# A change to a kernel

A Trainium2 kernel in raw Bass. Each change is traced through the code before it is run; then its result is given, and at the end why.

## The inputs

From the reference program:

~~~python
D_MODEL = 2048
BATCH = 1
SEQ = 256
DEPTH = 1
DEC_BATCH = 8
DEC_SEQ = 4
PAST_LEN = 2048
PAGE_SIZE = 128
RW_HEAD = 64
RW_WIDTH = D_MODEL // 2
RW_HEADS = RW_WIDTH // RW_HEAD
RW_DECAY_RANK = 64
RW_ICLR_RANK = 64
RW_COLS = 3 * RW_WIDTH + RW_DECAY_RANK + RW_ICLR_RANK
RW_SPLITS = (RW_WIDTH, 2 * RW_WIDTH, 3 * RW_WIDTH, 3 * RW_WIDTH + RW_DECAY_RANK)
GN_EPS = 64e-5
ML_HEADS = 4
ML_V_WIDTH = D_MODEL // 2
ML_QK_WIDTH = ML_V_WIDTH // 2
ML_DV = ML_V_WIDTH // ML_HEADS
ML_DQK = ML_QK_WIDTH // ML_HEADS
ML_CHUNK = 64
ML_COLS = 2 * ML_QK_WIDTH + 2 * ML_V_WIDTH + 2 * ML_HEADS
ML_SPLITS = (ML_QK_WIDTH, 2 * ML_QK_WIDTH, 2 * ML_QK_WIDTH + ML_V_WIDTH,
             2 * ML_QK_WIDTH + 2 * ML_V_WIDTH, 2 * ML_QK_WIDTH + 2 * ML_V_WIDTH + ML_HEADS)
POOL_WIDTH = D_MODEL // 2
POOL_WINDOWS = (2, 4, 8, 16)
POOL_GROUPS = len(POOL_WINDOWS)
POOL_GW = POOL_WIDTH // POOL_GROUPS
POOL_BUF = max(POOL_WINDOWS) - 1
N_BRANCH = 3
GATE_COLS = N_BRANCH * D_MODEL
~~~

## The kernel

This version passes the check below. Parts that the changes do not touch are left out, as marked.

~~~python
from contextlib import ExitStack
import numpy as np
import concourse.bass as bass
from concourse import mybir
F32 = mybir.dt.float32
F32R = mybir.dt.float32r
ALU = mybir.AluOpType
ACT = mybir.ActivationFunctionType
AX = mybir.AxisListType
P = 128
D = 2048
KD = D // P
NPR = 256
NB, NL = 8, 4
NSM = NB * NL
T = NPR + NSM
HALF = D // 2
KH = HALF // P
RWT = 25
XW = 1 + NPR + NB * (1 + NL)
# ... lines 21 to 28 left out
FRONT = 11504
GATE_SLOT, UP_SLOT, OUT_SLOT = (1, 0), (2, 3), (1, 2, 0)
NE = 32
SLOT = 4096
# ... lines 33 to 53 stand in the diff
    c["run_rw"] = np.tile(~(first_ml | (col == P)), (P, 1))
    c["run_ml"] = np.tile(~first_ml, (P, 1))
    c["restart"] = np.tile(np.where(first_ml, -1e30, 0.0), (P, 1))
    c["head_row"] = (s == (np.arange(MLH * P) // P)[None, :])
    c["inv_count"] = np.tile(np.concatenate([1.0 / np.minimum(w, np.arange(16) + 1) for w in WINDOWS]), (P, 1))
    c["slot_id"] = np.tile(np.arange(NE), (P, 1))
    c["expert_id"] = np.tile(np.arange(NE), (P, 1))
    at, o = {}, 0
    for n, a in c.items():
        at[n] = (o, o + a.shape[1])
        o += a.shape[1]
    return np.concatenate([a.astype(np.float32) for a in c.values()], 1), at
# ... lines 66 to 73 left out
class Steps:
    def __init__(self, ctx, nc, name, steps):
        self.sem = ctx.enter_context(nc.semaphore(name))
        self.steps = list(steps)
        assert len(set(self.steps)) == len(self.steps)
        self.place = {s: n + 1 for n, s in enumerate(self.steps)}
        self.n = len(self.steps)
        self.next = 0
        self.lap = 0
    def at(self, step, i=0):
        return (i + self.lap) * self.n + self.place[step]
    def done(self, ins, step):
        assert self.steps[self.next % self.n] == step, (step, self.steps[self.next % self.n])
        self.next += 1
        ins.then_inc(self.sem, 1)
    def left_out(self, eng, step, i, count=1):
        assert self.steps[self.next % self.n] == step
        eng.wait_ge(self.sem, self.at(step, i) - 1)
        self.next += count
        eng.sem_inc(self.sem, count)
NPAST = RWT * NB + KH * NB * BUF
def program(nc, A, O):
    with ExitStack() as ctx:
        at = {}
        def sb(name, shape, c=ctx):
            at[name] = -(-nc.sbuf_base // 32) * 32
            return c.enter_context(nc.sbuf_tensor(name, shape, F32))
# ... lines 101 to 104 left out
        def sem(name, c=ctx):
            return c.enter_context(nc.semaphore(name))
# ... lines 107 to 110 left out
        mrg = sb("mrg", [P, KD, T])
        ps = ctx.enter_context(nc.psum_tensor("ps", [P, 8, 512], F32))
        def K(name, rows=P, a=0, b=None, base=0):
            lo, hi = CONST_AT[name]
            return const[base:base + rows, lo + a:(hi if b is None else lo + b)]
        def par(name, i=0):
            if isinstance(i, int):
                return param[:, PARAM_AT[name] + i:PARAM_AT[name] + i + 1]
            return param[:, bass.ds(i + PARAM_AT[name], 1)]
# ... lines 120 to 126 left out
        with ExitStack() as mix:
            rwx = sb("rwx", [P, RWT, XW], mix)
# ... lines 129 to 145 left out
def stage_front(nc, ctx0, A, O, env):
    ring, xn, mrg, ps, const, param, K, par, rwx, o_ml, o_pool, rounded, placed = (
        env[k] for k in "ring xn mrg ps const param K par rwx o_ml o_pool rounded placed".split())
    with ExitStack() as ctx:
        sem = lambda n: ctx.enter_context(nc.semaphore(n))
        H = range(MLH)
# ... lines 152 to 199 left out
        turned = [f"vt{c}{e}" for e in range(2) for c in range(3)]
        pe_steps, dve_steps, act_steps, pool_steps = ["fg", "gt"] + heads("pool") + turned, [], [], []
        dve_steps = ["fx", "ig", "mn", "lf", "bcum", "g", "gmax", "M", "m", "wd", "wl"]
        act_steps = ["abs", "exp", "ln", "emt", "wprev", "ws", "gt"] + heads("pool") + turned
# ... lines 204 to 214 left out
        g_ = Steps(ctx, nc, "f_pool", pool_steps + ["pout", "ktm0", "ktm1", "gain", "y0", "o0", "ktm2", "y1", "o1", "ktm3", "y2", "o2", "y3"])
# ... lines 216 to 296 left out
        def _(pe):
            mm, ident = nc.tensor.matmul, K("ident")
            def tile(t):
                if t:
                    pe.wait_ge(w_high, t + 1)
                if t >= POOL_TILES:
                    pe.wait_ge(evac, t - 1 if t >= POOL_TILES + 2 else bank(t) + 1)
                o = ps[:, bank(t), 0:T]
                for k in range(KD):
                    if t == 0:
                        pe.wait_ge(*((first_high, k // 4 + 1) if k < 12 else (w_high, 1)))
                        pe.wait_ge(x_high, k + 1)
                        pe.wait_ge(x_rest, k + 1)
                    mm(o, high[:, t % 2, k, :], x_h[:, k, :], start=(k == 0), stop=False)
                    ins = mm(o, high[:, t % 2, k, :], x_l[:, k, :], start=False, stop=False)
                ins.then_inc(high_used, 1)
                pe.wait_ge(w_low, t + 1)
                for k in range(KD):
                    ins = mm(o, w_rest[:, t % SLOTS, k, :], x_h[:, k, :], start=False, stop=(k == KD - 1))
                ins.then_inc(tile_done, 1)
# ... lines 317 to 357 left out
            def numerators(h):
# ... lines 359 to 365 left out
                w0, w1, wsm = wts[:, 0:NPR], wts[:, NPR:384], wts[0:NSM, 384:416]
# ... lines 367 to 559 left out
        def _(dve):
            ts, tt, stt = nc.vector.tensor_scalar, nc.vector.tensor_tensor, nc.vector.scalar_tensor_tensor
            def rest(t):
                dve.wait_ge(w_high, t + 1)
                tt(w_rest[:, t % SLOTS, :, :], raw[:, t % SLOTS, :, :], high[:, t % 2, :, :], ALU.subtract).then_inc(w_low, 1)
# ... lines 565 to 576 left out
            def step(t):
# ... lines 578 to 614 left out
            def weights(h):
# ... lines 616 to 631 left out
                if h:
                    dve.wait_ge(g_.sem, g_.at(f"ktm{h - 1}"))
# ... lines 634 to 668 left out
            for k in range(KD):
                dve.wait_ge(x_high, k + 1)
                stt(out=x_l[:, k, :], in0=x[:, k, :], scalar=par("g_mix", k), in1=x_h[:, k, :], op0=ALU.mult,
                    op1=ALU.subtract).then_inc(x_rest, 1)
# ... lines 673 to 678 left out
            ts(rstd[:, :], ps[:, 7, 0:T], 1.0 / D, RMS_EPS, ALU.mult, ALU.add).then_inc(variance, 1)
# ... lines 680 to 716 left out
            dve.wait_ge(g_.sem, g_.at(f"y{MLH - 1}"))
# ... lines 718 to 720 left out
        def _(pool):
            tt, ts = nc.gpsimd.tensor_tensor, nc.gpsimd.tensor_scalar
# ... lines 723 to 734 left out
            for h in H:
                src = poolx[:, 2 * h:2 * h + 2, :]
                for i in range(h + 1):
                    o, s = win[i % 2], 1 << i
                    if i:
                        pool.wait_ge(g_.sem, g_.at(f"add{h}{i - 1}"))
                    elif h:
                        pool.wait_ge(g_.sem, g_.at(f"d{h - 1}"))
# ... lines 743 to 745 left out
                pool.wait_ge(g_.sem, g_.at(f"add{h}{h}"))
# ... lines 747 to 753 left out
                pool.wait_ge(g_.sem, g_.at(f"mean{h}"))
                inv = K("inv_count")[:, 16 * h:16 * h + 16]
                g_.done(tt(d[:, :, 0:16], src[:, :, BUF:BUF + 16], inv.unsqueeze(1).to_broadcast([P, 2, 16]), ALU.mult), f"first{h}")
                pool.wait_ge(g_.sem, g_.at(f"first{h}"))
# ... lines 758 to 779 left out
            def finished(h):
                pool.wait_ge(g_.sem, g_.at(f"y{h}"))
# ... lines 782 to 789 left out
            pool.wait_ge(g_.sem, g_.at("gain"))
# ... lines 791 to 796 left out
def stage_rwkv(nc, ctx0, A, O, env):
    ring, xn, mrg, ps, const, param, K, par, rwx, o_ml, o_pool, rounded, placed = (
        env[k] for k in "ring xn mrg ps const param K par rwx o_ml o_pool rounded placed".split())
    with ExitStack() as ctx:
        sem = lambda n: ctx.enter_context(nc.semaphore(n))
        sb = lambda n, s: ctx.enter_context(nc.sbuf_tensor(n, s, F32))
        H = range(2)
        f = sb("f", [P, 11, T])
        r, k, v_, kk, sg, csm, a_, er, ek, ekap, rkk = (f[:, j, :] for j in range(11))
        kr, kb = sb("kr", [P, 2, T]), sb("kb", [P, 2, T])
# ... lines 807 to 813 stand in the diff
        su, st_, sz = (sb(n, [NSM, 2, NSM]) for n in ("su", "st_", "sz"))
        sxm = sb("sxm", [NSM, 2, 2, NSM])
        sts = sb("sts", [P, NB, 64])
        vx, nx = sb("vx", [NSM, NB, P]), sb("nx", [NSM, NB, P])
        s0t = sb("s0t", [64, 2, 64])
        cen, ec, st0, st1 = sb("cen", [P, 2]), sb("ec", [P, 2]), sb("st0", [P, 64]), sb("st1", [P, 64])
        gtmp = sb("gtmp", [P, T])
# ... lines 821 to 826 left out
        x_h, x_old, x_new = env["x_h"], env["x_l"], env["x_new"]
        x_l, x_le = rounded("rx_low", [P, KD - 1, T], "ring", 8192), rounded("rx_low_end", [P, T], "x_low_end")
        low = lambda k: x_l[:, k, :] if k < KD - 1 else x_le[:, :]
        scratch = whole[:, 8192 + (KD - 1) * T:4 * SLOT]
# ... lines 831 to 886 stand in the diff
        def settled(eng):
            eng.sem_inc(carrier, 1)
        def tile(t, i):
            return t[bass.ds(i, 1), :, :].rearrange("o p n -> (o p) n")
        @block.sync
        def _(sp):
# ... lines 893 to 906 left out
            def load_small(i):
                settled(sp)
                sp.dma_start(wa[:, :], tile(A["w_lora"], i)).then_inc(wa_in, 16)
                sp.dma_start(sts[:, :, :], A["rw_s"][bass.ds(i, 1), :, :, :].rearrange("o p b v -> (o p) b v")).then_inc(st_in, 16)
            def store(i):
# ... lines 912 to 916 left out
                sp.dma_start(O["rw_s"][bass.ds(i, 1), :, :, :].rearrange("o p b v -> (o p) b v"), sts[:, :, :]).then_inc(st_out, 16)
# ... lines 918 to 942 left out
        def _(pe):
            mm, ident = nc.tensor.matmul, K("ident")
            pe.sem_inc(q.sem, q.n)
            with pe.Fori(0, N) as i:
                def filler(name, lo, hi):
                    kind, d, b = name[0], int(name[1]), int(name[2])
# ... lines 949 to 955 stand in the diff
                        if hi == KH:
                            q.done(ins, name)
                        return
                    o = ps[:, 6 if name == "G01" else 0, 0:T]
                    if lo == 0:
                        pe.wait_ge(a.sem, a.at("h" + name[1:], i))
                        if name == "G00":
                            pe.wait_ge(xl_in, KD)
                            pe.wait_ge(v.sem, v.at("s11", i - 1))
                        elif name == "G01":
                            pe.wait_ge(a.sem, a.at("ys", i - 1))
                        else:
                            pe.wait_ge(v.sem, v.at({"G10": "s00", "G11": "s10"}[name], i))
                    for t in range(lo, hi):
                        k = t // 2 if t < 2 * KD else t - 2 * KD
                        if t < 2 * KD:
                            ins = mm(o, high[:, k, :], low(k) if t % 2 else x_h[:, k, :], start=(t == 0), stop=False)
                            if t == 2 * KD - 1:
                                q.done(ins, "H" + name[1:])
                            continue
                        if k == 0:
                            pe.wait_ge(v.sem, v.at("l" + name[1:], i))
                        ins = mm(o, w_rest[:, b, k, :], x_h[:, k, :], start=False, stop=(k == KD - 1))
                    if hi == 3 * KD:
                        q.done(ins, name)
                hs = lambda h: slice(64 * h, 64 * h + 64)
# ... lines 982 to 1012 left out
                for h in H:
                    if h == 0:
                        pe.wait_ge(a.sem, a.at("tr2", i))
                    else:
                        pe.wait_ge(v.sem, v.at("bk00", i))
                    settled(pe)
                    for x in H:
                        ins = mm(ps[0:NSM, 2 + h, x * 64:x * 64 + 64], kb[hs(h), x, NPR:T], kr[hs(h), :, NPR:T],
                                 start=True, stop=True)
# ... lines 1022 to 1082 stand in the diff
                    ins = mm(ps[:, 4, 64 * h:64 * h + 64], kkm[:, h, 0, 0, :], vt(0, h), start=True, stop=True)
                q.done(ins, "g0")
                for h in H:
                    o = ps[0:NSM, 4, P + 64 * h:P + 64 * h + 64]
                    mm(o, sk[:, h, 0, 0, :], vt(2, h, NSM), start=True, stop=False)
                    ins = mm(o, K("ident", NSM)[:, 0:NSM], s0t[0:NSM, h, :], start=False, stop=True)
# ... lines 1089 to 1091 left out
                pe.wait_ge(v.sem, v.at("u6", i))
# ... lines 1093 to 1143 left out
                pe.wait_ge(g_.sem, g_.at("nx", i))
# ... lines 1145 to 1157 left out
        def _(act):
# ... lines 1159 to 1165 left out
            with act.Fori(0, N) as i:
# ... lines 1167 to 1170 left out
                        act.wait_ge(q.sem, q.at("H" + order[n - 1], i if n else i - 1))
# ... lines 1172 to 1175 left out
                def tanh(name):
                    act.wait_ge(v.sem, v.at("s" + name, i))
                    a.done(fn(gate, gate, ACT.Tanh, scale=0.5), "G" + name)
                split("00")
                act.wait_ge(dxd, 6)
# ... lines 1181 to 1189 left out
                act.wait_ge(v.sem, v.at("kk", i))
# ... lines 1191 to 1195 left out
                tanh("00")
                tanh("01")
                for c in range(3):
                    n = P if c < 2 else NSM
# ... lines 1200 to 1217 stand in the diff
                a.done(fn(rhs[0:NSM, 2, :], ps[0:NSM, 4, P:2 * P], ACT.Copy), "gs")
                act.wait_ge(q.sem, q.at("sas", i))
                a.done(fn(nsa[:, 0, :], ps[:, 5, 0:P], ACT.Copy, scale=-1.0), "sa0")
                act.wait_ge(q.sem, q.at("sas", i))
# ... lines 1222 to 1236 left out
            act.wait_ge(q.sem, q.at("U11", N - 1))
# ... lines 1238 to 1240 left out
        def _(dve):
            ts, tt, stt = nc.vector.tensor_scalar, nc.vector.tensor_tensor, nc.vector.scalar_tensor_tensor
# ... lines 1243 to 1248 left out
            def mix(x, out, mu):
                mix_prompt(x, out, mu)
                return mix_samples(x, out, mu)
# ... lines 1252 to 1254 left out
            tt(dx[:, 0:XW - 1], rwx[:, 24, 0:XW - 1], rwx[:, 24, 1:XW], ALU.subtract).then_inc(dxd, 1)
            dve.wait_ge(dxd, 1)
            mix_prompt(rwx[:, 24, :], lora, par("mu", 24)).then_inc(mixed, 1)
            dve.wait_ge(mixed, 1)
            mix_samples(rwx[:, 24, :], lora, par("mu", 24)).then_inc(mixed, 1)
            dve.wait_ge(mixed, 2)
            for n, (out, row) in enumerate(((k, 8), (r, 0))):
                tt(dx[:, 0:XW - 1], rwx[:, row, 0:XW - 1], rwx[:, row, 1:XW], ALU.subtract).then_inc(dxd, 1)
                dve.wait_ge(dxd, 2 + 2 * n)
                mix(rwx[:, row, :], out, par("mu", row)).then_inc(dxd, 1)
                dve.wait_ge(dxd, 3 + 2 * n)
            ts(kk, k, par("k_k", 0), None, ALU.mult).then_inc(dxd, 1)
            dve.wait_ge(dxd, 6)
            with dve.Fori(0, N) as i:
                W = lambda s: dve.wait_ge(v.sem, v.at(s, i))
                WQ = lambda s: dve.wait_ge(q.sem, q.at(s, i))
                WA = lambda s: dve.wait_ge(a.sem, a.at(s, i))
                i2 = i * 2
                def rest(name, lo, hi):
                    if lo == 0:
                        WA("h" + name)
                    b = int(name[1])
                    ins = tt(w_rest[:, b, lo:hi, :], raw[:, b, lo:hi, :], high[:, lo:hi, :], ALU.subtract)
                    if hi == KD:
                        v.done(ins, "l" + name)
                def scaled(name):
                    n = ("00", "01", "10", "11").index(name)
                    dve.wait_ge(v.sem, v.at("m" + ("11", "00", "01", "10")[n], i if n else i - 1))
                    WQ("G" + name)
                    v.done(tt(gate, ps[:, 6 if name == "01" else 0, 0:T], rstd[:, :], ALU.mult), "s" + name)
# ... lines 1285 to 1310 left out
                def merge(d, b):
                    if d == b == 0:
                        dve.wait_ge(xl_in, KD)
                    WQ(f"U{d}{b}")
                    WA(f"G{d}{b}")
                    if b == 1:
                        dve.wait_ge(g_.sem, g_.at("m0", i) if d else g_.at("m1", i - 1))
                    o = gtmp[:, :] if b else mrg[:, bass.ds(i2 + d, 1), :].rearrange("p o t -> p (o t)")
                    v.done(stt(out=o, in0=gate, scalar=1.0, in1=ps[:, (1, 7)[b], 0:T], op0=ALU.add, op1=ALU.mult), f"m{d}{b}")
# ... lines 1320 to 1334 left out
                merge(0, 0)
                scaled("01")
                merge(0, 1)
                for x in H:
                    for h in H:
                        WQ(f"bk{x}{h}")
# ... lines 1341 to 1399 stand in the diff
                v.done(tt(st1[:, :], ps[:, 2, 0:64], st0[:, :], ALU.add), "s1a")
                W("s1a")
                v.done(ts(st1[:, :], st1[:, :], er[:, NPR - 1:NPR], None, ALU.mult), "s1")
                WQ("ds")
                v.done(tt(sts[:, :, :], sts[:, :, :], ps[:, 5, :].rearrange("p (b n) -> p b n", b=NB), ALU.add), "ds")
                W("ds")
# ... lines 1406 to 1421 left out
                v.done(stt(out=rwx[:, bass.ds(i, 1), 0:T].rearrange("p o t -> p (o t)"), in0=ekap, scalar=par("gn_b", i),
                           in1=csm, op0=ALU.add, op1=ALU.add), "o")
        @block.gpsimd
        def _(pool):
            tt = nc.gpsimd.tensor_tensor
            pool.sem_inc(g_.sem, g_.n)
# ... lines 1428 to 1457 stand in the diff
                m = mrg[:, bass.ds(i * 2 + 1, 1), :].rearrange("p o t -> p (o t)")
                g_.done(tt(m, m, gtmp[:, :], ALU.add), "m1")
            pool.wait_ge(q.sem, q.at("U11", N - 1))
            for k in range(10, KD):
# ... lines 1462 to 1471 left out
ROWS = (P, P, NSM)
# ... lines 1473 to 1487 left out
def stage_merge(nc, ctx0, A, O, env):
    ring, xn, mrg, ps, const, K, par, rwx, rounded, placed = (
# ... lines 1490 to 1495 left out
    with ExitStack() as ctx:
        sem = lambda n: ctx.enter_context(nc.semaphore(n))
# ... lines 1498 to 1503 left out
        rest = places["rest"]
# ... lines 1505 to 1512 left out
        rh, rl, mh, ml = (sem(f"g_{n}") for n in ("rh", "rl", "mh", "ml"))
        wh, wl, w_used, uh, ul, u_used = (sem(f"g_{n}") for n in ("wh", "wl", "wused", "uh", "ul", "uused"))
# ... lines 1515 to 1523 left out
        turned, mv_out, qs_zero = sem("g_turned"), sem("g_mv"), sem("g_qs")
# ... lines 1525 to 1530 left out
        def tile(t, i):
            return t[bass.ds(i, 1), :, :].rearrange("o p n -> (o p) n")
# ... lines 1533 to 1588 left out
        def _(pe):
            mm, ident = nc.tensor.matmul, K("ident")
# ... lines 1591 to 1615 left out
            for j in range(TILES):
# ... lines 1617 to 1633 left out
                if j == KD + 2 * XH:
                    evacuated(pe, KD + 2 * XH - 1)
                    for m in range(2):
                        for h in range(XH):
                            ins = nc.tensor.transpose(ps[:, 2 + m, h * P:(h + 1) * P], vt[:, h, m * P:(m + 1) * P], ident)
                        ins.then_inc(turned, 1)
# ... lines 1640 to 1818 left out
def stage_cross(nc, ctx0, A, O, env):
    ring, res, ps, const, K, rounded, placed = (env[k] for k in "ring xn ps const K rounded placed".split())
# ... lines 1821 to 1823 left out
    par = env["par"]
    with ExitStack() as ctx:
        pr = placed("pr", [P, 3, MEM], "mrg")
        seen, pt = placed("seen", [P, P], "mrg", 768), placed("pt", [P, 2, 2, P], "mrg", 1024)
# ... lines 1828 to 1830 left out
        rest = env["cross"]["rest"]
# ... lines 1832 to 1834 left out
        cleared, squared = ctx.enter_context(nc.semaphore("x_cleared")), ctx.enter_context(nc.semaphore("x_squared"))
        J = range(9)
# ... lines 1837 to 1839 left out
        pe_steps = ["s0", "s1"] + sum([ahead("s", j) + [f"t{j}"] + ([f"o{j - 1}"] if j else []) + (["seen"] if j == 6 else []) for j in J], []) + ["o8"]
# ... lines 1841 to 1887 left out
            mm, ident = nc.tensor.matmul, K("ident")
# ... lines 1889 to 1936 left out
                    pe.wait_ge(a.sem, a.at("seen"))
                    q.done(nc.tensor.transpose(ps[:, 4, P:2 * P], seen[:, :], ident), "seen")
# ... lines 1939 to 1975 left out
                act.wait_ge(q.sem, q.at("seen" if order[j] is None else f"o{j}"))
# ... lines 1977 to 2054 left out
    ring, res, ps, const, K, par, placed, rounded = (env[k] for k in "ring xn ps const K par placed rounded".split())
# ... lines 2056 to 2060 left out
        sem = lambda n: ctx.enter_context(nc.semaphore(n))
        sb = lambda n, s, t=F32: ctx.enter_context(nc.sbuf_tensor(n, s, t))
# ... lines 2063 to 2084 left out
        y_low, scattered, last, f_square, f_summed, scaled = (
            sem(f"e_{n}") for n in ("ylow", "scattered", "last", "fsq", "fsum", "fgain"))
# ... lines 2087 to 2094 left out
        pe_steps = ["t", "u0"] + [f"s{k}" for k in range(KH)] + ["u1"] + [f"s{k}" for k in range(KH, KD)]
# ... lines 2096 to 2115 left out
                sp.wait_ge(q.sem, q.at("u0", 0))
# ... lines 2117 to 2148 left out
            mm, ident = nc.tensor.matmul, K("ident")
# ... lines 2150 to 2186 left out
            def turned():
                for c in range(C):
                    ins = nc.tensor.transpose(ps[:, 3, c * P:c * P + ROWS[c]], take[0:ROWS[c], c, :],
                                              K("ident", ROWS[c], 0, ROWS[c]))
                q.done(ins, "t")
# ... lines 2192 to 2242 left out
                pe.wait_ge(ar.sem, ar.at("scaled"))
# ... lines 2244 to 2262 left out
                pe.wait_ge(a.sem, a.at("x0", i - 1))
# ... lines 2264 to 2267 left out
                pe.wait_ge(a.sem, a.at("x1", i - 1))
# ... lines 2269 to 2271 left out
                pe.wait_ge(a.sem, a.at("x2", i - 1))
# ... lines 2273 to 2339 left out
            def turned(i):
                act.wait_ge(q.sem, q.at("t", i))
                act.wait_ge(v.sem, v.at("y", i - 1))
                a.done(fn(takeT[:, :], ps[:, 3, 0:T], ACT.Copy, accum_out=slot_gate[:, :]), "t")
# ... lines 2344 to 2608 left out
~~~

## The check

Each version is built for the chip and then run in the instruction-level simulator with its race detector on. The run must end, and the outputs must be finite and agree with the reference within bounds. A version can fail by a data race, a semaphore race, a deadlock, NaN or inf, wrong values, a read of memory that it has not written, or a refusal by the build. The simulator fills memory that was never written with NaN and refuses most reads of bytes that still belong to an earlier tile. The race detector takes semaphore waits and drains, with what follows from them, as order. Queue order serves between TensorE's matmuls and transposes, except in the row-tile case below; on another engine it does not order a compute instruction's write after an earlier compute instruction's read, whatever the distance. It also counts as data races, when nothing orders them, two engines on one PSUM bank and 32-partition quadrant, reads included; two matmuls from different row tiles of one tiling mode into one bank and quadrant; and two Pool instructions in which different Q7 cores both read or both write the same 16 partitions, the cores being counted from each operand's start partition. A wait on an engine's compute instruction covers its earlier compute instructions. Most reads of SBUF or PSUM bytes last written under another tensor's name are refused, padding included.

## Change 1, to the kernel above

~~~diff
--- before.py
+++ after.py
@@ -33,21 +33,25 @@
 ALPHA = float(np.exp(-0.5))
 RMS_EPS, GN_EPS = 1e-6, 64e-5
 LEVELS = (1, 2, 4, 8, 16, 32, 64)
+BLK = 32
+NBLK = P // BLK
+NIN = 5
 def constants():
     s = np.arange(P)[:, None]
     t = np.arange(P)[None, :]
     c = {}
     c["ident"] = (s == t)
     c["lt_le"] = np.concatenate([s < t, s <= t], 1)
-    for m in LEVELS:
-        c[f"level{m}"] = (s // (2 * m) == t // (2 * m)) & (s // m < t // m)
+    level = {m: (s // (2 * m) == t // (2 * m)) & (s // m < t // m) for m in LEVELS}
+    c["ident_c"] = (s % BLK == t[:, :BLK])
+    c["level_c"] = np.concatenate([np.tile(level[m][:BLK, :BLK], (NBLK, 1)) for m in LEVELS if m < BLK], 1)
     c["heads"] = (s // 64 == t // 64)
     c["ones"] = np.ones((P, P))
     c["ones_dv"] = np.full((P, P), 1.0 / DV)
     same = (s // NL == t // NL)[:, :NSM] & (s < NSM)
     c["seq_lt_le"] = np.concatenate([same & (s < t)[:, :NSM], same & (s <= t)[:, :NSM]], 1)
     for m in (1, 2):
-        c[f"seq_level{m}"] = c[f"level{m}"][:, :NSM] & (s < NSM)
+        c[f"seq_level{m}"] = level[m][:, :NSM] & (s < NSM)
     c["of_seq"] = ((s % NSM) // NL == np.arange(NB)[None, :])
     col = np.arange(T)
     first_ml = (col == 0) | ((col >= NPR) & ((col - NPR) % NL == 0))
@@ -807,7 +811,9 @@
         dx = sb("dx", [P, XW])
         wa = sb("wa", [P, P])
         tok = sb("tok", [P, 3, 3 * P])
-        xm = sb("xm", [P, 2, 4, P])
+        xm = sb("xm", [P, NIN, 4, BLK])
+        bc = sb("bc", [P, 4, BLK])
+        tm64 = sb("tm64", [P, 4, 64])
         rhs = sb("rhs", [P, 3, P])
         nsa = sb("nsa", [P, 3, P])
         sk = sb("sk", [NSM, 2, 2, 2, NSM])
@@ -831,56 +837,38 @@
         kkm = scratch[:, 0:1024].rearrange("p (h c x t) -> p h c x t", h=2, c=2, x=2)
         bbm = scratch[:, 1024:2048].rearrange("p (h c x t) -> p h c x t", h=2, c=2, x=2)
         um = scratch[:, 2048:2560].rearrange("p (j t) -> p j t", j=4)
-        tm = scratch[:, 2560:3072].rearrange("p (j t) -> p j t", j=4)
-        zm = scratch[:, 3072:3584].rearrange("p (j t) -> p j t", j=4)
+        tc, uc, zc = (scratch[:, 2560 + 128 * n:2688 + 128 * n].rearrange("p (j t) -> p j t", j=4) for n in range(3))
+        flat = lambda x: x.rearrange("p j t -> p (j t)")
+        wtmp = scratch[0:64, 2944:3456]
+        z6 = scratch[64:128, 2944:3200].rearrange("p (j t) -> p j t", j=4)
         gate = scratch[:, 3584:3584 + T]
-        wtmp = zm.rearrange("p j t -> p (j t)")[0:64, :]
+        block_ = lambda n: slice(BLK * n, BLK * n + BLK)
         seq = lambda x: x[:, NPR:T].rearrange("p (b l) -> p b l", l=NL)
         mixed = sem("w_mixed")
         gate_slots, up_slots = env["gate_slots"], env["up_slots"]
         xl_in, xl_out = sem("w_xlin"), sem("w_xlout")
         wa_in, st_in, st_out, stp_out = sem("w_wa"), sem("w_stin"), sem("w_stout"), sem("w_stp")
-        LV = range(len(LEVELS))
         pe_steps = ["U00", "z", "a", "ss", "H00", "G00", "U01", "H01", "G01", "tr0", "tr1", "tr2"]
         pe_steps += [f"bk{x}{h}" for x in H for h in H] + ["sk0", "sk1", "w0", "w1"]
-        fill_after = {1: ["G10"], 3: ["U10"]}
-        for l in LV:
-            pe_steps += [f"z{l}"] + ([] if l == 0 else (["H10"] if l == 1 else []) + [f"t{l}", f"u{l}"] if l < 6 else ["U11", f"u{l}"])
-            if l in fill_after:
-                pe_steps += fill_after[l]
-            if l < 2:
-                pe_steps += [f"sz{l}"] + ([f"su{l}"] if l else [])
+        pe_steps += ["z1", "ub1", "t1", "sz0", "H10", "z2", "ub2", "t2", "sz1", "z3", "ub3", "t3", "su1", "U10", "z4", "ub4", "t4", "G10",
+                     "z5", "u5", "z6", "u6", "U11"]
         pe_steps += ["g0", "gs", "sa0", "sas", "y0", "ys", "s0", "g1", "H11", "sa1", "y1", "s1", "ds", "G11", "mean", "bonus", "var"]
         q = Steps(ctx, nc, "w_pe", pe_steps)
         dve_steps = ["dx_v", "us_v", "sg", "a", "cs", "cen", "csc", "csm", "ssm", "l00",
                      "rec", "kk", "kap", "rt", "b", "bt", "l01", "ka", "kp", "kt", "rkk", "s00", "m00", "s01", "m01"]
-        dve_steps += [f"bk{x}{h}" for x in H for h in H] + ["sk0", "sk1", "wm0", "w0", "wm1", "w1"]
-        for l in LV:
-            dve_steps += (["l10"] if l == 1 else []) + ([f"u{l}", f"t{l}"] if l == 0 else [f"t{l}", f"u{l}"] if l < 6 else [f"u{l}"])
-            if l < 2:
-                dve_steps += ["su0", "st0"] if l == 0 else ["su1"]
-            if l == 2:
-                dve_steps += ["s10", "dx_k", "us_k", "kkr", "dx_r", "us_r"]
-            if l == 3:
-                dve_steps += ["m10"]
-            if l == 5:
-                dve_steps += ["l11"]
+        dve_steps += [f"bk{x}{h}" for x in H for h in H] + ["bc", "x0", "xt", "t0", "sk0", "sk1", "wm0", "w0"]
+        dve_steps += ["ub1", "wm1", "w1", "t1", "su0", "st0", "ub2", "l10", "t2", "dx_k", "us_k", "ub3", "kkr", "t3", "su1", "dx_r", "ub4",
+                      "us_r", "t4", "ua", "s10", "t5", "u5", "m10", "u6", "l11"]
         dve_steps += ["s0", "s1a", "s1", "ds", "dsp", "ysum", "s11", "d", "m11", "ve", "grec", "y", "bon", "o"]
         v = Steps(ctx, nc, "w_dve", dve_steps)
         act_steps = ["h00", "kksq", "tz", "ta", "root", "h01", "ek", "er", "ekap", "ec", "G00", "G01", "tr0", "tr1", "tr2", "h10"]
-        for l in LV:
-            act_steps += ([f"z{l}"] if l else []) + (["sz1"] if l == 1 else [])
-            if l == 3:
-                act_steps += ["G10", "h11"]
+        act_steps += ["z1", "z2", "sz1", "z3", "z4", "h11", "z5", "G10", "z6"]
         act_steps += ["g0", "gs", "sa0", "sas", "g1", "sa1", "ys", "G11", "sq", "groot"]
         a = Steps(ctx, nc, "w_act", act_steps)
-        pool_steps = []
-        for l in LV:
-            pool_steps += [f"x{l}"] + ([f"sx{l}"] if l < 2 else []) + (["vx"] if l == 2 else []) + (["m0"] if l == 3 else [])
-        g_ = Steps(ctx, nc, "w_pool", pool_steps + ["nx", "m1"])
+        g_ = Steps(ctx, nc, "w_pool", ["x1", "sx0", "x2", "sx1", "vx", "m0", "td", "ud", "nx", "m1"])
         for s_ in (q, v, a, g_):
             s_.lap = 1
-        dxd = sem("w_dx")
+        dxd, cleared = sem("w_dx"), sem("w_cleared")
         carrier = sem("w_carrier")
         block = ctx.enter_context(nc.Block())
         N = KH
@@ -949,7 +937,7 @@
                     if kind == "U":
                         if lo == 0:
                             pe.wait_ge(up_slots[b], i * 32 + 16 * d + 16)
-                            pe.wait_ge(v.sem, v.at(f"m1{b}", i - 1) if d == 0 else v.at(f"m0{b}", i))
+                            pe.wait_ge(v.sem, v.at(f"m1{b}", i - 1) if d == 0 else v.at(("wm0", "su1")[b], i))
                         for t in range(lo, hi):
                             src = (o_ml, o_pool)[b]
                             ins = mm(ps[:, (1, 7)[b], 0:T], w_up[:, b, t, :], src[:, t, :], start=(t == 0), stop=(t == KH - 1))
@@ -1022,61 +1010,94 @@
                     q.done(ins, f"sk{h}")
                 pe.wait_ge(st_in, i * 16 + 16)
                 for h in H:
-                    pe.wait_ge(v.sem, v.at(("bk01", "bk10")[h], i))
+                    if h == 1:
+                        pe.wait_ge(v.sem, v.at("m01", i))
                     settled(pe)
                     for y in H:
-                        ins = mm(ps[NSM * y:NSM * y + NSM, 4 + h, :], kr[hs(h), y, NPR:T], sts[hs(h), :, :], start=True, stop=True)
+                        ins = mm(ps[NSM * y:NSM * y + NSM, (1, 7)[h], :], kr[hs(h), y, NPR:T], sts[hs(h), :, :], start=True, stop=True)
                     q.done(ins, f"w{h}")
+                def forward(l):
+                    pe.wait_ge(g_.sem, g_.at("x1" if l == 1 else "x2", i))
+                    pe.wait_ge(v.sem, v.at("sk1" if l == 1 else f"t{l - 1}", i))
+                    settled(pe)
+                    for j in range(4):
+                        for n in range(NBLK):
+                            ins = mm(ps[block_(j), 3 + n, 0:BLK], xm[block_(n), l, j, :], tc[block_(n), j, :], start=True, stop=True)
+                    q.done(ins, f"z{l}")
+                    for j in range(4):
+                        ins = mm(ps[block_(j), 2, 0:P], tc[:, j, :], ident, start=True, stop=True)
+                    q.done(ins, f"ub{l}")
+                def back(l):
+                    pe.wait_ge(a.sem, a.at(f"z{l}", i))
+                    pe.wait_ge(v.sem, v.at(f"ub{l}", i))
+                    settled(pe)
+                    for n in range(NBLK):
+                        for j in range(4):
+                            ins = mm(ps[block_(n), 3 + j, 0:BLK], uc[block_(j), n, :], zc[block_(j), n, :], start=True, stop=True)
+                    q.done(ins, f"t{l}")
+                def sample(step, left, right):
+                    settled(pe)
+                    for h in H:
+                        ins = mm(ps[0:NSM, 7, h * NSM:(h + 1) * NSM], left(h), right(h), start=True, stop=True)
+                    q.done(ins, step)
                 filler("G10", 0, 12)
-                for l in LV:
-                    pe.wait_ge(g_.sem, g_.at(f"x{l}", i))
-                    pe.wait_ge(v.sem, v.at("bk11" if l == 0 else f"t{l - 1}", i))
-                    if l:
-                        pe.wait_ge(a.sem, a.at(f"z{l - 1}", i)) if l > 1 else None
-                    for j in range(4):
-                        ins = mm(ps[:, 6, j * P:(j + 1) * P], xm[:, l % 2, j, :], ident if l == 0 else tm[:, j, :],
+                forward(1)
+                filler("G10", 12, 22)
+                back(1)
+                pe.wait_ge(v.sem, v.at("wm1", i))
+                pe.wait_ge(g_.sem, g_.at("sx0", i))
+                sample("sz0", lambda h: sxm[:, 0, h, :], lambda h: K("ident", NSM)[:, 0:NSM])
+                filler("G10", 22, 32)
+                forward(2)
+                filler("U10", 0, 2)
+                back(2)
+                pe.wait_ge(g_.sem, g_.at("sx1", i))
+                pe.wait_ge(v.sem, v.at("st0", i))
+                sample("sz1", lambda h: sxm[:, 1, h, :], lambda h: st_[:, h, :])
+                filler("U10", 2, 4)
+                forward(3)
+                filler("U10", 4, 6)
+                back(3)
+                pe.wait_ge(a.sem, a.at("sz1", i))
+                pe.wait_ge(v.sem, v.at("w1", i))
+                sample("su1", lambda h: sz[:, h, :], lambda h: su[:, h, :])
+                filler("U10", 6, 8)
+                forward(4)
+                filler("G10", 32, 40)
+                back(4)
+                filler("G10", 40, 48)
+                pe.wait_ge(v.sem, v.at("t4", i))
+                settled(pe)
+                for j in range(4):
+                    for g in range(2):
+                        ins = mm(ps[block_(2 * g + 1), 3 + 2 * g, j * BLK:(j + 1) * BLK], bbm[block_(2 * g), j // 2, j % 2, 0, block_(2 * g + 1)],
+                                 tc[block_(2 * g), j, :], start=True, stop=True)
+                q.done(ins, "z5")
+                filler("U11", 0, 2)
+                pe.wait_ge(a.sem, a.at("z5", i))
+                pe.wait_ge(v.sem, v.at("ua", i))
+                settled(pe)
+                for j in range(4):
+                    mm(ps[block_(1), 4, j * BLK:(j + 1) * BLK], uc[block_(1), j, :], zc[block_(1), j, :], start=True, stop=True)
+                    for g in range(2):
+                        ins = mm(ps[block_(2 * g), 4 + 2 * g, j * BLK:(j + 1) * BLK], zc[block_(2 * g + 1), j, :], uc[block_(2 * g + 1), j, :],
                                  start=True, stop=True)
-                    q.done(ins, f"z{l}")
-                    if l == 0:
-                        pe.wait_ge(v.sem, v.at("w0", i))
-                        pe.wait_ge(g_.sem, g_.at("sx0", i))
-                        settled(pe)
-                        for h in H:
-                            ins = mm(ps[0:NSM, 4, h * NSM:(h + 1) * NSM], sxm[:, 0, h, :], K("ident", NSM)[:, 0:NSM], start=True, stop=True)
-                        q.done(ins, "sz0")
-                        filler("G10", 12, 18)
-                        continue
-                    name, *parts = {1: ("G10", 18, 32, 48), 2: ("U10", 0, 2, 4), 3: ("U10", 4, 6, 8), 4: ("U11", 0, 2, 3),
-                                     5: ("U11", 3, 5, 6), 6: ("U11", 6, 8)
-                                    }.get(l, (None,))
-                    if name:
-                        filler(name, *parts[0:2])
-                    pe.wait_ge(a.sem, a.at(f"z{l}", i))
-                    pe.wait_ge(v.sem, v.at(f"u{l - 1}", i))
-                    if l == 1:
-                        pe.wait_ge(v.sem, v.at("sk1", i))
-                    if l < 6:
-                        for j in range(4):
-                            ins = mm(ps[:, 2, j * P:(j + 1) * P], um[:, j, :], zm[:, j, :], start=True, stop=True)
-                        q.done(ins, f"t{l}")
-                    for j in range(4):
-                        ins = mm(ps[:, 3, j * P:(j + 1) * P], zm[:, j, :], um[:, j, :], start=True, stop=True)
-                    q.done(ins, f"u{l}")
-                    if len(parts) == 3:
-                        filler(name, *parts[1:3])
-                    if l == 1:
-                        pe.wait_ge(g_.sem, g_.at("sx1", i))
-                        pe.wait_ge(v.sem, v.at("st0", i))
-                        settled(pe)
-                        for h in H:
-                            ins = mm(ps[0:NSM, 4, h * NSM:(h + 1) * NSM], sxm[:, 1, h, :], st_[:, h, :], start=True, stop=True)
-                        q.done(ins, "sz1")
-                        pe.wait_ge(a.sem, a.at("sz1", i))
-                        pe.wait_ge(v.sem, v.at("w1", i))
-                        settled(pe)
-                        for h in H:
-                            ins = mm(ps[0:NSM, 5, h * NSM:(h + 1) * NSM], sz[:, h, :], su[:, h, :], start=True, stop=True)
-                        q.done(ins, "su1")
+                q.done(ins, "u5")
+                filler("U11", 2, 4)
+                pe.wait_ge(g_.sem, g_.at("td", i))
+                pe.wait_ge(v.sem, v.at("u5", i))
+                settled(pe)
+                for j in range(4):
+                    ins = mm(ps[64:128, 3, j * 64:(j + 1) * 64], bbm[0:64, j // 2, j % 2, 0, 64:128], tm64[0:64, j, :], start=True, stop=True)
+                q.done(ins, "z6")
+                filler("U11", 4, 6)
+                pe.wait_ge(g_.sem, g_.at("ud", i))
+                pe.wait_ge(a.sem, a.at("z6", i))
+                settled(pe)
+                for j in range(4):
+                    ins = mm(ps[0:64, 5, j * 64:(j + 1) * 64], z6[:, j, :], um[64:128, j, 64:128], start=True, stop=True)
+                q.done(ins, "u6")
+                filler("U11", 6, 8)
                 vt = lambda c, h, n=P: tok[0:n, c, 64 * h:64 * h + 64]
                 pe.wait_ge(v.sem, v.at("su1", i))
                 for h in H:
@@ -1200,18 +1221,24 @@
                     act.wait_ge(q.sem, q.at(f"tr{c}", i))
                     a.done(fn(tok[0:n, c, :], ps[0:n, (5, 1, 2)[c], 0:3 * P], ACT.Copy), f"tr{c}")
                 split("10")
-                for l in range(1, 7):
+                for l in range(1, 5):
                     act.wait_ge(q.sem, q.at(f"z{l}", i))
-                    act.wait_ge(q.sem, q.at(f"u{l - 1}", i)) if l > 1 else act.wait_ge(v.sem, v.at("w1", i))
-                    a.done(fn(zm, ps[:, 6, :].rearrange("p (j t) -> p j t", j=4), ACT.Copy), f"z{l}")
-                    if l == 1:
+                    if l > 1:
+                        act.wait_ge(q.sem, q.at(f"t{l - 1}", i))
+                    a.done(fn(zc, ps[:, 3:7, 0:BLK], ACT.Copy), f"z{l}")
+                    if l == 2:
                         act.wait_ge(q.sem, q.at("sz1", i))
-                        a.done(fn(sz[:, :, :], ps[0:NSM, 4, 0:64].rearrange("p (h t) -> p h t", h=2), ACT.Copy), "sz1")
-                    if l == 2:
+                        a.done(fn(sz[:, :, :], ps[0:NSM, 7, 0:64].rearrange("p (h t) -> p h t", h=2), ACT.Copy), "sz1")
+                    if l == 3:
                         split("11", 0, 8)
-                    if l == 3:
-                        tanh("10")
+                    if l == 4:
                         split("11", 8, 16)
+                act.wait_ge(q.sem, q.at("z5", i))
+                fn(zc[block_(1), :, :], ps[block_(1), 3, 0:P].rearrange("p (j t) -> p j t", j=4), ACT.Copy)
+                a.done(fn(zc[block_(3), :, :], ps[block_(3), 5, 0:P].rearrange("p (j t) -> p j t", j=4), ACT.Copy), "z5")
+                tanh("10")
+                act.wait_ge(q.sem, q.at("z6", i))
+                a.done(fn(z6, ps[64:128, 3, 0:256].rearrange("p (j t) -> p j t", j=4), ACT.Copy), "z6")
                 act.wait_ge(q.sem, q.at("gs", i))
                 a.done(fn(rhs[:, 0, :], ps[:, 4, 0:P], ACT.Copy), "g0")
                 act.wait_ge(q.sem, q.at("gs", i))
@@ -1341,59 +1368,83 @@
                         out = (kkm, bbm)[x][:, h, :, :, :].rearrange("p c x t -> p c (x t)")
                         v.done(tt(out, ps[:, 3 + 2 * x + h, :].rearrange("p (c n) -> p c n", c=2),
                                   K("lt_le").unsqueeze(1).to_broadcast([P, 2, 256]), ALU.mult), f"bk{x}{h}")
+                bb = bbm[:, :, :, 0, :].rearrange("p h c t -> p (h c) t")
+                W("bk11")
+                for n in range(NBLK):
+                    ins = nc.vector.tensor_copy(bc[block_(n), :, :], bb[block_(n), :, block_(n)])
+                v.done(ins, "bc")
+                W("bc")
+                level = lambda l: K("level_c")[:, l * BLK:(l + 1) * BLK].unsqueeze(1).to_broadcast([P, 4, BLK])
+                v.done(tt(xm[:, 0, :, :], bc[:, :, :], level(0), ALU.mult), "x0")
+                W("x0")
+                v.done(nc.vector.transpose(flat(uc), flat(xm[:, 0, :, :])), "xt")
+                W("xt")
+                v.done(tt(tc, K("ident_c").unsqueeze(1).to_broadcast([P, 4, BLK]), uc, ALU.subtract), "t0")
                 for h in H:
                     WQ(f"sk{h}")
                     v.done(tt(sk[:, h, :, :, :].rearrange("p x y t -> p x (y t)"),
                               ps[0:NSM, 2 + h, 0:128].rearrange("p (x n) -> p x n", x=2),
                               K("seq_lt_le", NSM).unsqueeze(1).to_broadcast([NSM, 2, 64]), ALU.mult), f"sk{h}")
-                for h in H:
+                def decay(h):
                     WQ(f"w{h}")
                     if h:
                         W("w0")
-                    v.done(tt(wtmp.rearrange("p (b n) -> p b n", b=NB), ps[0:64, 4 + h, :].rearrange("p (b n) -> p b n", b=NB),
+                    v.done(tt(wtmp.rearrange("p (b n) -> p b n", b=NB), ps[0:64, (1, 7)[h], :].rearrange("p (b n) -> p b n", b=NB),
                               K("of_seq", 64).unsqueeze(2).to_broadcast([64, NB, 64]), ALU.mult), f"wm{h}")
                     W(f"wm{h}")
                     v.done(nc.vector.tensor_reduce(s0t[:, h, :], wtmp.rearrange("p (b n) -> p n b", b=NB), AX.X, ALU.add), f"w{h}")
+                def turned(l):
+                    WQ(f"ub{l}")
+                    v.done(nc.vector.tensor_copy(flat(uc), ps[:, 2, 0:P]), f"ub{l}")
+                def updated(l):
+                    WQ(f"t{l}")
+                    v.done(tt(tc, tc, ps[:, 3:7, 0:BLK], ALU.subtract), f"t{l}")
+                def differences(n, off):
+                    x = rwx[:, bass.ds(i + off, 1), :].rearrange("p o x -> p (o x)")
+                    v.done(tt(dx[:, 0:XW - 1], x[:, 0:XW - 1], x[:, 1:XW], ALU.subtract), f"dx_{n}")
+                def mixes(n, out, off):
+                    x = rwx[:, bass.ds(i + off, 1), :].rearrange("p o x -> p (o x)")
+                    W(f"dx_{n}")
+                    v.done(mix(x, out, par("mu", i + off)), f"us_{n}")
                 j4 = lambda x: x.rearrange("p (j t) -> p j t", j=4)
                 h2 = lambda x: x.rearrange("p (h t) -> p h t", h=2)
-                for l in LV:
-                    if l == 0:
-                        one4 = K("ident").unsqueeze(1).to_broadcast([P, 4, P])
-                        one2 = K("ident", NSM)[:, 0:NSM].unsqueeze(1).to_broadcast([NSM, 2, NSM])
-                        dve.wait_ge(g_.sem, g_.at("sx0", i))
-                        v.done(tt(um, one4, xm[:, 0, :, :], ALU.subtract), "u0")
-                        WQ("z0")
-                        v.done(tt(tm, one4, j4(ps[:, 6, :]), ALU.subtract), "t0")
-                        v.done(tt(su[:, :, :], one2, sxm[:, 0, :, :], ALU.subtract), "su0")
-                        WQ("sz0")
-                        v.done(tt(st_[:, :, :], one2, h2(ps[0:NSM, 4, 0:64]), ALU.subtract), "st0")
-                        continue
-                    if l == 1:
-                        rest("10", 0, 16)
-                    if l < 6:
-                        WQ(f"t{l}")
-                        v.done(tt(tm, tm, j4(ps[:, 2, :]), ALU.subtract), f"t{l}")
-                    WQ(f"u{l}")
-                    v.done(tt(um, um, j4(ps[:, 3, :]), ALU.subtract), f"u{l}")
-                    if l == 1:
-                        WQ("su1")
-                        v.done(tt(su[:, :, :], su[:, :, :], h2(ps[0:NSM, 5, 0:64]), ALU.subtract), "su1")
-                    if l == 2:
-                        scaled("10")
-                        for n, out, off in (("k", k, 9), ("r", r, 1)):
-                            x = rwx[:, bass.ds(i + off, 1), :].rearrange("p o x -> p (o x)")
-                            v.done(tt(dx[:, 0:XW - 1], x[:, 0:XW - 1], x[:, 1:XW], ALU.subtract), f"dx_{n}")
-                            W(f"dx_{n}")
-                            v.done(mix(x, out, par("mu", i + off)), f"us_{n}")
-                            W(f"us_{n}")
-                            if n == "k":
-                                v.done(ts(kk, k, par("k_k", i + 1), None, ALU.mult), "kkr")
-                    if l == 3:
-                        merge(1, 0)
-                    if l == 4:
-                        rest("11", 0, 8)
-                    if l == 5:
-                        rest("11", 8, 16)
+                one2 = K("ident", NSM)[:, 0:NSM].unsqueeze(1).to_broadcast([NSM, 2, NSM])
+                decay(0)
+                turned(1)
+                decay(1)
+                updated(1)
+                dve.wait_ge(g_.sem, g_.at("sx0", i))
+                v.done(tt(su[:, :, :], one2, sxm[:, 0, :, :], ALU.subtract), "su0")
+                WQ("sz0")
+                v.done(tt(st_[:, :, :], one2, h2(ps[0:NSM, 7, 0:64]), ALU.subtract), "st0")
+                rest("10", 0, 8)
+                turned(2)
+                rest("10", 8, 16)
+                updated(2)
+                differences("k", 9)
+                mixes("k", k, 9)
+                turned(3)
+                W("us_k")
+                v.done(ts(kk, k, par("k_k", i + 1), None, ALU.mult), "kkr")
+                updated(3)
+                WQ("su1")
+                v.done(tt(su[:, :, :], su[:, :, :], h2(ps[0:NSM, 7, 0:64]), ALU.subtract), "su1")
+                differences("r", 1)
+                turned(4)
+                mixes("r", r, 1)
+                updated(4)
+                W("t4")
+                v.done(nc.vector.transpose(flat(uc), flat(tc)), "ua")
+                scaled("10")
+                WQ("u5")
+                v.done(ts(tm64[block_(1), :, 0:BLK], j4(ps[block_(1), 4, 0:P]), -1.0, None, ALU.mult), "t5")
+                ts(um[block_(0), :, block_(1)], j4(ps[block_(0), 4, 0:P]), -1.0, None, ALU.mult)
+                v.done(ts(um[block_(2), :, block_(3)], j4(ps[block_(2), 6, 0:P]), -1.0, None, ALU.mult), "u5")
+                rest("11", 0, 8)
+                merge(1, 0)
+                WQ("u6")
+                v.done(ts(um[0:64, :, 64:128], j4(ps[0:64, 5, 0:256]), -1.0, None, ALU.mult), "u6")
+                rest("11", 8, 16)
                 WQ("s0")
                 v.done(ts(st0[:, :], ps[:, 2, 0:64], er[:, P - 1:P], ec[:, 1:2], ALU.mult, ALU.mult), "s0")
                 WQ("s1")
@@ -1428,30 +1479,37 @@
             def spread(out, src):
                 return tt(out, src.unsqueeze(1).to_broadcast([NSM, NB, P]),
                           K("of_seq", NSM).unsqueeze(2).to_broadcast([NSM, NB, P]), ALU.mult)
+            nc.gpsimd.memset(um, 0.0)
+            nc.gpsimd.memset(tm64[:, :, :], 0.0).then_inc(cleared, 1)
+            pool.wait_ge(cleared, 1)
             for k in range(1, KD, 2):
                 nc.gpsimd.tensor_copy(low(k), x_old[:, k, :]).then_inc(xl_in, 1)
             with pool.Fori(0, N) as i:
-                bb = bbm[:, :, :, 0, :].rearrange("p h c t -> p (h c) t")
-                for l in LV:
-                    if l == 0:
-                        pool.wait_ge(v.sem, v.at("bk11", i))
-                    if l >= 2:
-                        pool.wait_ge(q.sem, q.at(f"z{l - 2}", i))
-                        if l == 2:
-                            pool.wait_ge(v.sem, v.at("u0", i))
-                    g_.done(tt(xm[:, l % 2, :, :], bb, K(f"level{LEVELS[l]}").unsqueeze(1).to_broadcast([P, 4, P]), ALU.mult), f"x{l}")
-                    if l < 2:
-                        if l == 0:
-                            pool.wait_ge(v.sem, v.at("sk1", i))
-                        g_.done(tt(sxm[:, l, :, :], sk[:, :, 1, 0, :],
-                                   K(f"seq_level{LEVELS[l]}", NSM).unsqueeze(1).to_broadcast([NSM, 2, NSM]), ALU.mult), f"sx{l}")
-                    if l == 2:
-                        pool.wait_ge(a.sem, a.at("tr2", i))
-                        g_.done(spread(vx[:, :, :], tok[0:NSM, 2, 0:P]), "vx")
-                    if l == 3:
-                        pool.wait_ge(v.sem, v.at("m01", i))
-                        m = mrg[:, bass.ds(i * 2, 1), :].rearrange("p o t -> p (o t)")
-                        g_.done(tt(m, m, gtmp[:, :], ALU.add), "m0")
+                level = lambda l, n: K("level_c")[:, l * BLK:(l + n) * BLK].rearrange("p (l t) -> p l t", l=n)
+                pool.wait_ge(v.sem, v.at("bc", i))
+                g_.done(tt(xm[:, 1, :, :], bc[:, :, :], level(1, 1).to_broadcast([P, 4, BLK]), ALU.mult), "x1")
+                def sample_level(l):
+                    g_.done(tt(sxm[:, l, :, :], sk[:, :, 1, 0, :],
+                               K(f"seq_level{LEVELS[l]}", NSM).unsqueeze(1).to_broadcast([NSM, 2, NSM]), ALU.mult), f"sx{l}")
+                pool.wait_ge(v.sem, v.at("sk1", i))
+                sample_level(0)
+                g_.done(tt(xm[:, 2:NIN, :, :], bc[:, :, :].unsqueeze(1).to_broadcast([P, NIN - 2, 4, BLK]),
+                           level(2, NIN - 2).unsqueeze(2).to_broadcast([P, NIN - 2, 4, BLK]), ALU.mult), "x2")
+                sample_level(1)
+                pool.wait_ge(a.sem, a.at("tr2", i))
+                g_.done(spread(vx[:, :, :], tok[0:NSM, 2, 0:P]), "vx")
+                pool.wait_ge(v.sem, v.at("m01", i))
+                m = mrg[:, bass.ds(i * 2, 1), :].rearrange("p o t -> p (o t)")
+                g_.done(tt(m, m, gtmp[:, :], ALU.add), "m0")
+                pool.wait_ge(v.sem, v.at("t4", i))
+                settled(pool)
+                nc.gpsimd.tensor_copy(tm64[block_(0), :, 0:BLK], tc[block_(0), :, :])
+                g_.done(nc.gpsimd.tensor_copy(tm64[block_(1), :, BLK:2 * BLK], tc[block_(1), :, :]), "td")
+                pool.wait_ge(v.sem, v.at("ua", i))
+                settled(pool)
+                for n in reversed(range(NBLK)):
+                    ins = nc.gpsimd.tensor_copy(um[block_(n), :, block_(n)], uc[block_(n), :, :])
+                g_.done(ins, "ud")
                 pool.wait_ge(a.sem, a.at("sas", i))
                 g_.done(spread(nx[:, :, :], nsa[0:NSM, 2, :]), "nx")
                 pool.wait_ge(v.sem, v.at("m11", i))
~~~

### Trace

1. Hunks in order.
- Constants: `level{m}` is replaced by `ident_c` [128,32] and `level_c` [128,160].
- Buffers: `xm` becomes [P,5,4,32]; `bc` and `tm64` are new.
- Scratch: `tc`, `uc`, `zc` at 2560, 2688, 2816; `wtmp` on partitions 0-63 at 2944:3456; `z6` on partitions 64-127 at 2944:3200. New step lists and semaphore `cleared`.
- `U10` and `U11` now wait on `wm0` and `su1`.
- PE: `w0`, `w1` move to banks 1, 7; 32-wide tiled `forward`/`back` on banks 2-6; samples in bank 7; `z5`, `u5`, `z6`, `u6`.
- ACT: copies into `zc`, `sz`, `z6`.
- DVE: `bc`, `x0`, `xt`, `t0`, `ub*`, `t*`, `ua`, `t5`, `u5`, `u6`.
- Pool: two memsets, `x1`, `x2`, and 32-partition copies `td`, `ud`.

2. Space. `xm` falls from 4096 to 2560 bytes per partition; `bc` adds 512 and `tm64` 1024, net zero. Scratch has 16384−8192−4320 = 3872 elements and `gate` still ends at 3584+288 = 3872. `zc` ends at 2944, so it no longer aliases `wtmp`, which accounts for the dropped ACT wait on `w1`.

3. Step order against the `Steps` asserts. PE emits z1, ub1, t1, sz0, H10 (t = 31 in `filler("G10", 22, 32)`), z2, ub2, t2, sz1, z3, ub3, t3, su1, U10, z4, ub4, t4, G10, z5, u5, z6, u6, U11. DVE emits bc … w0, ub1, wm1, w1, t1, su0, st0, ub2, l10, t2, dx_k, us_k, ub3, kkr, t3, su1, dx_r, ub4, us_r, t4, ua, s10, t5, u5, m10, u6, l11. ACT emits z1, z2, sz1, z3, z4, h11, z5, G10, z6. Pool emits x1, sx0, x2, sx1, vx, m0, td, ud. All four agree with their lists.

4. Legality. Outputs start at partitions 0/32/64/96, which the Trainium skill, "TensorE: Matmul & The Clock Gate", gives as the tile positions; both operands of each matmul start on the same partition. The DVE transposes are SBUF to SBUF in 32×32 blocks. No Pool operand lies in PSUM.

5. Row tiles against banks. `forward`: rows `block_(n)` go to bank 3+n. `back`: rows `block_(j)` go to bank 3+j. Each bank has one row tile. `z5`: row tile 0 to bank 3, row tile 2 to bank 5. `u5`: row tile 1 to bank 4 (quadrants 1 and 0), row tile 3 to bank 6. No bank and quadrant receives two row tiles inside a group.

6. PSUM hand-overs.
- Bank 1: `w0` follows `a.at("tr2")` and `v.at("bk00")`, the latter after `m00`; `U10` waits `wm0`.
- Bank 7: `w1` waits `m01`, `sz0` waits `wm1`, `sz1` waits `st0`, `su1` waits ACT `sz1`, `U11` waits DVE `su1`.
- Banks 2-6: `forward(1)` waits DVE `sk1`, which covers `bk*`, `sk0`, `t0`. `forward(2..4)` waits `t{l-1}`, which covers `ub{l-1}`. `back(l)` waits ACT `z{l}`.
- `z5` waits `t4`; `u5` waits ACT `z5`, freeing banks 3 and 5 for `z6` and `u6`; `z6` waits DVE `u5`, freeing bank 4 for `g0`.
The chain is unbroken.

7. Same-engine write after read on DVE. `t0` reads `uc` and `turned(1)` rewrites it: `W("wm0")` lies between. `us_k` reads `dx` and `dx_r` rewrites it: `W("us_k")` lies between. `ua` has `W("t4")`. Across laps, `xt` and `t0` rewrite `uc` and `tc`, read by Pool `ud` and `td`; PE waited on both before `u6`, and DVE did `WQ("u6")`. For i = 0 no such reader exists; i = 3 and i = 7 behave alike.

8. First reads. `z6` reads `tm64[0:64]`: block (0, 32:64) is the memset zero, the rest comes from `td` and `t5`. `u6` reads `um[64:128, j, 64:128]`: diagonals from `ud`, upper block from `u5`, lower block zero. `pool.wait_ge(cleared, 1)` precedes everything that follows on Pool, and DVE reaches its writes through `sx0`. Every byte read has a writer.

9. Values. With T = Uᵀ: `forward` gives Z = XᵀT at (block j, bank n) and Tᵀ in `uc[block j, n]`; `back` gives T·Z at (block n, bank j), matching `tc`. `z5` = B01ᵀT0, `t5` = −T1·Z, `u5` = −ZᵀU1, and `z6`/`u6` repeat this at width 64. These are the block-inverse formulas.

10. Cycles. `rest("10", 0, 8)` needs `h10`, issued before ACT `z1`. `split("11")` needs `H10`, issued before `z2`. `tanh("10")` needs `s10`, which needs PE `G10`, issued before `z5`. `m10` needs `U10` and ACT `G10`, neither behind `m10`. The SP waits on weight slots are left out. No cycle appears in the printed lines.

11. Pool neighbours. `m0` is `tt(m, m, gtmp[:, :], ALU.add)`: it reads and writes partitions 0-127 from start 0, so cores 2 and 3 serve 32-63. The next step, `td`, contains `tensor_copy(tm64[block_(1), :, BLK:2 * BLK], tc[block_(1), :, :])`. Its operands start at 32, so by the check's counting cores 0 and 1 read and write partitions 32-63. Different cores thus both read and both write the same 16 partitions. Is `m0` ordered before `td`?
- Between them stand `pool.wait_ge(v.sem, v.at("t4", i))` and `settled(pool)`, a `sem_inc(carrier, 1)`, which is neither a wait nor a drain.
- DVE `t4` follows PE `t4`. PE's waits on Pool's `g_.sem` up to there are `x1`, `sx0`, `x2`, `sx1`; all precede `vx` and `m0`.
- DVE's waits on Pool's `g_.sem` up to there are `m1` of lap i−1 and `sx0`. Its wait on `m0` sits in `merge(1, 1)`, after `s11`.
- In semaphore values at i = 0 (n = 10, lap 1): the highest Pool value awaited is `sx1` = 14, and `m0` is 16.
- The Trainium skill, "GPSIMD Engine Reference", states that consecutive Pool instructions are no barrier between Q7 cores: a core starts the next instruction once its own share is finished.
No printed wait covers `m0`, so the pair is unordered from lap 0 on.

12. Remaining Pool pairs. `ud` waits `ua`, which follows `t4` and adds no Pool value; its copies at partitions 96, 64 and 32 meet `m0` in the same way. `td` and `ud` use cores 0 and 1 for each block alike. `x2` is covered through `t4`. `m1` waits `m11`, behind `u6` and therefore `ud`. The memsets are closed by `cleared`.

13. Weighing. The step lists, banks, first reads and algebra close. The one open fault is `m0` against the offset copy in `td`, then those in `ud`. The order is missing on every schedule, since the detector goes by waits. The two instructions touch different tensors; the check words the rule by partitions and counts read against read, so shared bytes do not appear to be required, and this reading is the main uncertainty. The expected first failure is a data race on Pool in lap 0, at `td`.

Verdict before the run: it fails with a data race (chance of passing: 30 in 100).

### Result

The version failed with a data race.

~~~text
RaceCondition: Serialization hazard (Pool instruction with Q7 core 2 reading SBUF partitions 32-47 then Pool instruction with Q7 core 0 reading SBUF partitions 32-47): the earlier instruction is Pool instruction #106 and engine Pool is only synchronized with Pool instructions through #104 when the current instruction issues; two Q7 cores both reading, or both writing, the same 16 SBUF partitions at the same time can corrupt data and hang the Pool engine (seen on trn2 hardware). Make the Pool engine wait for the earlier instruction's completion before it issues the current one.
Earlier instruction:
I-6263 :  PL TensorTensor out=[dt.float32@mrg_set:R[Pool_tmp_6270][[4608, 128], [1, 288]]] in=[dt.float32@mrg_set:R[Pool_tmp_6270][[4608, 128], [1, 288]], dt.float32@gtmp_set:[[288, 128], [1, 288]]] op=AluOpType.add  update:S[w_pool]++1
Current instruction:
I-6277 :  PL TensorCopy out=[dt.float32@tm64_set+8224:[[256, 32], [64, 4], [1, 32]]] in=[dt.float32@ring_set+539360:[[16384, 32], [1, 128]]]  update:S[w_pool]++1
~~~

## Why change 1 failed

Another version passed the same check. Against the failing version (the hunks that bear on the fault; one other is left out):

~~~diff
--- before.py
+++ after.py
@@ -858,14 +858,14 @@
                      "rec", "kk", "kap", "rt", "b", "bt", "l01", "ka", "kp", "kt", "rkk", "s00", "m00", "s01", "m01"]
         dve_steps += [f"bk{x}{h}" for x in H for h in H] + ["bc", "x0", "xt", "t0", "sk0", "sk1", "wm0", "w0"]
         dve_steps += ["ub1", "wm1", "w1", "t1", "su0", "st0", "ub2", "l10", "t2", "dx_k", "us_k", "ub3", "kkr", "t3", "su1", "dx_r", "ub4",
-                      "us_r", "t4", "ua", "s10", "t5", "u5", "m10", "u6", "l11"]
+                      "us_r", "t4", "ua", "s10", "t5", "u5", "u6", "m10", "l11"]
         dve_steps += ["s0", "s1a", "s1", "ds", "dsp", "ysum", "s11", "d", "m11", "ve", "grec", "y", "bon", "o"]
         v = Steps(ctx, nc, "w_dve", dve_steps)
         act_steps = ["h00", "kksq", "tz", "ta", "root", "h01", "ek", "er", "ekap", "ec", "G00", "G01", "tr0", "tr1", "tr2", "h10"]
-        act_steps += ["z1", "z2", "sz1", "z3", "z4", "h11", "z5", "G10", "z6"]
+        act_steps += ["z1", "z2", "sz1", "z3", "z4", "h11", "td", "z5", "ud", "z6", "G10"]
         act_steps += ["g0", "gs", "sa0", "sas", "g1", "sa1", "ys", "G11", "sq", "groot"]
         a = Steps(ctx, nc, "w_act", act_steps)
-        g_ = Steps(ctx, nc, "w_pool", ["x1", "sx0", "x2", "sx1", "vx", "m0", "td", "ud", "nx", "m1"])
+        g_ = Steps(ctx, nc, "w_pool", ["x1", "sx0", "x2", "sx1", "vx", "m0", "nx", "m1"])
         for s_ in (q, v, a, g_):
             s_.lap = 1
         dxd, cleared = sem("w_dx"), sem("w_cleared")
@@ -1084,14 +1084,13 @@
                                  start=True, stop=True)
                 q.done(ins, "u5")
                 filler("U11", 2, 4)
-                pe.wait_ge(g_.sem, g_.at("td", i))
+                pe.wait_ge(a.sem, a.at("td", i))
                 pe.wait_ge(v.sem, v.at("u5", i))
                 settled(pe)
                 for j in range(4):
                     ins = mm(ps[64:128, 3, j * 64:(j + 1) * 64], bbm[0:64, j // 2, j % 2, 0, 64:128], tm64[0:64, j, :], start=True, stop=True)
                 q.done(ins, "z6")
                 filler("U11", 4, 6)
-                pe.wait_ge(g_.sem, g_.at("ud", i))
                 pe.wait_ge(a.sem, a.at("z6", i))
                 settled(pe)
                 for j in range(4):
@@ -1233,12 +1232,19 @@
                         split("11", 0, 8)
                     if l == 4:
                         split("11", 8, 16)
+                act.wait_ge(v.sem, v.at("t4", i))
+                fn(tm64[block_(0), :, 0:BLK], tc[block_(0), :, :], ACT.Copy)
+                a.done(fn(tm64[block_(1), :, BLK:2 * BLK], tc[block_(1), :, :], ACT.Copy), "td")
                 act.wait_ge(q.sem, q.at("z5", i))
                 fn(zc[block_(1), :, :], ps[block_(1), 3, 0:P].rearrange("p (j t) -> p j t", j=4), ACT.Copy)
                 a.done(fn(zc[block_(3), :, :], ps[block_(3), 5, 0:P].rearrange("p (j t) -> p j t", j=4), ACT.Copy), "z5")
-                tanh("10")
+                act.wait_ge(v.sem, v.at("ua", i))
+                for n in reversed(range(NBLK)):
+                    ins = fn(um[block_(n), :, block_(n)], uc[block_(n), :, :], ACT.Copy)
+                a.done(ins, "ud")
                 act.wait_ge(q.sem, q.at("z6", i))
                 a.done(fn(z6, ps[64:128, 3, 0:256].rearrange("p (j t) -> p j t", j=4), ACT.Copy), "z6")
+                tanh("10")
                 act.wait_ge(q.sem, q.at("gs", i))
                 a.done(fn(rhs[:, 0, :], ps[:, 4, 0:P], ACT.Copy), "g0")
                 act.wait_ge(q.sem, q.at("gs", i))
@@ -1501,15 +1507,6 @@
                 pool.wait_ge(v.sem, v.at("m01", i))
                 m = mrg[:, bass.ds(i * 2, 1), :].rearrange("p o t -> p (o t)")
                 g_.done(tt(m, m, gtmp[:, :], ALU.add), "m0")
-                pool.wait_ge(v.sem, v.at("t4", i))
-                settled(pool)
-                nc.gpsimd.tensor_copy(tm64[block_(0), :, 0:BLK], tc[block_(0), :, :])
-                g_.done(nc.gpsimd.tensor_copy(tm64[block_(1), :, BLK:2 * BLK], tc[block_(1), :, :]), "td")
-                pool.wait_ge(v.sem, v.at("ua", i))
-                settled(pool)
-                for n in reversed(range(NBLK)):
-                    ins = nc.gpsimd.tensor_copy(um[block_(n), :, block_(n)], uc[block_(n), :, :])
-                g_.done(ins, "ud")
                 pool.wait_ge(a.sem, a.at("sas", i))
                 g_.done(spread(nx[:, :, :], nsa[0:NSM, 2, :]), "nx")
                 pool.wait_ge(v.sem, v.at("m11", i))
~~~

The message pairs I-6263, the Pool step `m0`, `tt(m, m, gtmp[:, :], ALU.add)`, with I-6277, the copy into `tm64[block_(1), :, BLK:2 * BLK]` from `tc[block_(1), :, :]`. The offsets confirm it: 8224 = 32·256 + 32 in `tm64`, and 539360 = 32·16384 + 15072 in `ring`, where 15072 = 8192 + 4320 + 2560 is the start of `tc`.

The deciding rule comes from the check and the message: cores are counted from each operand's start partition, and two cores must not both read the same 16 partitions unordered, whatever the tensors. `m0` starts at partition 0, so core 2 reads 32-47; the copy starts at 32, so core 0 reads them. Between the two stand only the wait on DVE `t4`, `settled(pool)`, which is a `sem_inc`, and the copy of block 0, which no wait follows. `t4` carries Pool's progress up to `sx1`, two instructions before `m0`, which matches #104 against #106. In the original kernel `m0` had no Pool neighbour starting at an offset partition in the printed lines.

The passing version deletes `td` and `ud` from Pool, issues them as `ACT.Copy` behind waits on `t4` and `ua`, and points PE at `a.at("td", i)`. That removes the pair, a cure.

The message reports corruption and hangs on trn2.

The trace in hindsight. Step 11 decided it: it named `m0` and the offset copy in `td`, and its values 14 and 16 have the same gap of two as #104 and #106. The result settles the doubt of step 13: shared bytes are not required, since `mrg` and `gtmp` race against `tc`, read against read. The second fault, `ud` against `m0` in step 12, was not reported separately; the passing version lacks it, because `ud` also moved to ACT. Step 10 rested on left-out SP waits, and step 3's `h11` on partly printed code.

To carry over. When a change adds a Pool instruction whose operands start at partition 32, 64 or 96, check that a semaphore wait, direct or through another engine, or an explicit drain covers every earlier Pool instruction that also reads, or also writes, those partitions from another start, even on unrelated tensors. A `sem_inc` on the Pool queue supplies no such order.
